# A change to a kernel

A Trainium2 kernel in raw Bass. Each change is traced through the code before it is run; then its result is given, and at the end why.

## The inputs

From the reference program:

~~~python
D_MODEL = 1024
BATCH = 1
SEQ = 512
DEPTH = 2
N_MEM = 256
NORM_EPS = 1e-6
ROPE_THETA = 500000.0
HEAD_DIM = 64
ROT_DIM = HEAD_DIM // 4
BLOCK = 128
LRU_WIDTH = D_MODEL
LRU_HEADS = 4
LRU_HEAD_DIM = LRU_WIDTH // LRU_HEADS
CONV_WIDTH = 4
LRU_C = 8.0
B_HEADS = 8
B_WIDTH = B_HEADS * HEAD_DIM
DILATED_PATTERN = ((128, 1), (512, 4), (2048, 16))
C_HEADS = 16
C_KV_HEADS = 2
C_WINDOW = 128
C_Q_WIDTH = C_HEADS * HEAD_DIM
C_KV_WIDTH = C_KV_HEADS * HEAD_DIM
C_QKV = C_Q_WIDTH + 2 * C_KV_WIDTH
XA_HEADS = 4
XA_HEAD_DIM = 128
XA_WIDTH = XA_HEADS * XA_HEAD_DIM
D_FF = -(-8 * D_MODEL // (3 * 256)) * 256
AB_IN = 2 * LRU_WIDTH + 3 * B_WIDTH
AB_SPLITS = (LRU_WIDTH, 2 * LRU_WIDTH, 2 * LRU_WIDTH + B_WIDTH, 2 * LRU_WIDTH + 2 * B_WIDTH)
AB_OUT = LRU_WIDTH + B_WIDTH
N_EVEN = (DEPTH + 1) // 2
N_ODD = DEPTH // 2
NEG = -1e30
kernel_name = "hybrid_rglru_dilated_swa_sink_block"
~~~

The reference program's inputs, by name, type and shape:

~~~text
x: float32 [1, 512, 1024]
mem: float32 [1, 256, 1024]
mix_norm: float32 [2, 1024]
ab_w_in: float32 [1, 1024, 3584]
lru_conv_w: float32 [1, 4, 1024]
lru_conv_b: float32 [1, 1024]
lru_wa: float32 [1, 4, 256, 256]
lru_ba: float32 [1, 4, 256]
lru_wx: float32 [1, 4, 256, 256]
lru_bx: float32 [1, 4, 256]
lru_lambda: float32 [1, 1024]
ab_w_out: float32 [1, 1536, 1024]
c_w_qkv: float32 [1, 1024, 1280]
c_b_qkv: float32 [1, 1280]
c_sinks: float32 [1, 16]
c_w_out: float32 [1, 1024, 1024]
c_b_out: float32 [1, 1024]
xa_norm: float32 [2, 1024]
xa_mem_norm: float32 [2, 1024]
xa_wq: float32 [2, 1024, 512]
xa_wkv: float32 [2, 1024, 1024]
xa_wo: float32 [2, 512, 1024]
ffn_norm: float32 [2, 1024]
ffn_w_gate_up: float32 [2, 1024, 5632]
ffn_w_down: float32 [2, 2816, 1024]
final_norm: float32 [1024]
~~~

## The kernel

This version passes the check below. Parts that the changes do not touch are left out, as marked.

~~~python
import concourse.bass as bass
from concourse import mybir
from contextlib import ExitStack
F32 = mybir.dt.float32
F32R = mybir.dt.float32r
ALU = mybir.AluOpType
ACT = mybir.ActivationFunctionType
AX = mybir.AxisListType
P = 128
T = 512
D = 1024
DB = D // P
# ... lines 13 to 27 left out
CHUNK = (12, 10)
PLAIN = 3
QUADS = (CHUNK[0] - 2 * PLAIN, CHUNK[1])
PAIRS0 = {(0, 0): PLAIN, (0, 1): CHUNK[0] // 2, (1, 0): 11 + PLAIN, (1, 1): 11 + CHUNK[0] // 2}
QUAD0 = {(0, 0): 0, (0, 1): QUADS[0], (1, 0): sum(QUADS), (1, 1): sum(QUADS) + QUADS[0]}
# ... lines 33 to 39 left out
for _l in (0, 1):
    if _l:
        STAGES += [("qkv_q0", 1, 4), ("qkv_kv", 1, 2), ("window", 2, 4), ("out1", 2, 4)]
    STAGES += [(f"xq{_l}", 1, 4), (f"xattn{_l}", 2, 2), (f"xo{_l}", 2, 2),
               (f"up{_l}0", PLAIN, 4), (f"quads{_l}0", QUADS[0], 0), (f"down{_l}0", 2, CHUNK[0] // 2),
               (f"quads{_l}1", QUADS[1], 0), (f"down{_l}1", 2, CHUNK[1] // 2)]
# ... lines 46 to 85 left out
def counts(lead, window):
    table, value = {}, 0
    for l in (0, 1):
        for c in (0, 1):
            order = [(0, i) for i in lead]
            for n in range(QUADS[c]):
                order += [(n + later, i) for later, i in window if n + later < QUADS[c]]
            for n, i in order:
                value += 1
                table[QUAD0[l, c] + n, i] = value
# ... lines 96 to 105 left out
def window_plan():
# ... lines 107 to 109 left out
    start = [sum(wide[:i]) for i in range(TB)]
    blocks = [[(i, j, start[i] + P * (j - first[i])) for i in c for j in range(first[i], i + 1)] for c in chunks]
    return dict(chunks=chunks, first=first, wide=wide, start=start, base=[start[c[0]] for c in chunks], blocks=blocks,
                c_wide=[P * len(b) for b in blocks], width=sum(wide))
# ... lines 114 to 119 left out
def trunk(nc, x, mem, w_in, w_gates, w_out0, w_qkv, w_out1, xa_wq, xa_wkv, xa_wo, w_gate_up, w_down,
          vectors, gains, mask0, mask1, rope_cos, rope_sin, identity, out):
    ctx = ExitStack()
    with ctx:
# ... lines 124 to 133 left out
        z_fh, z_fl = zone(4 * CHUNK[0] * T), zone(4 * CHUNK[0] * T)
# ... lines 135 to 144 left out
        f_hi = at("f_hi", [P, CHUNK[0], T], F32R, z_fh)
        f_lo = at("f_lo", [P, CHUNK[0], T], F32R, z_fl)
        lru_r = at("lru_r", [P, DB, T], F32, z_fh)
        lru_a = at("lru_a", [P, DB, T], F32, z_fl)
        mem_hi = [at("mem_hi0", [P, DB, M], F32R, z_y), f_hi[:, 8:12, :].rearrange("p a (b n) -> p (a b) n", n=M)]
        mem_lo = [at("mem_lo0", [P, DB, M], F32R, z_y + 8192), f_lo[:, 8:12, :].rearrange("p a (b n) -> p (a b) n", n=M)]
# ... lines 151 to 153 left out
        ff_u = at("ff_u", [P, 2, T], F32, z_y + 4096)
# ... lines 155 to 179 left out
        zf_hi, zf_lo = f_hi[:, 4:12, :], f_lo[:, 4:12, :]
# ... lines 181 to 234 left out
        AFTER_RUN = {UNIT0[f"down{l}{c}"] + j: (QUAD0[l, c] + QUADS[c], j) for l, c in runs() for j in range(SLOTS)}
# ... lines 236 to 263 left out
        s_ff_prod, s_ff_hi, s_ff_lo = sem("s_ff_prod"), sem("s_ff_hi"), sem("s_ff_lo")
# ... lines 265 to 269 left out
        s_q_silu, s_q_prod, s_q_hi = sem("s_quad_silu"), sem("s_quad_prod"), sem("s_quad_f_hi")
# ... lines 271 to 373 left out
        def _(sp):
# ... lines 375 to 382 left out
            def unit(u, parts):
# ... lines 384 to 390 left out
                for lo, hi, src in parts:
                    sp.dma_start(raw[:, u_static % SLOTS, :, lo:hi], src).then_inc(s_raw[u_static % SLOTS], 32 // len(parts))
# ... lines 393 to 408 left out
            def ff(l, c):
                f0 = sum(CHUNK[:c]) * P
                if c == 0:
                    u0 = UNIT0[f"up{l}0"]
# ... lines 413 to 418 left out
                for n in range(QUADS[c]):
                    q = QUAD0[l, c] + n
# ... lines 421 to 432 left out
                stream(f"down{l}{c}", w_down[l][f0:f0 + CHUNK[c] * P, :], CHUNK[c] // 2)
# ... lines 434 to 472 left out
                unit(UNIT0["mixer"] + Y_UNITS + j, [(0, 512, rows(xa_wkv[0], 2 * P * j, 0))])
            for l in (0, 1):
                if l:
                    sp.wait_ge(mx["s_scores"], 2 * STEPS)
                    sp.dma_start(m1[:], mask1).then_inc(s_mask, 16)
                    stream("qkv_q0", w_qkv, 4)
                    for j in range(2):
                        src = w_qkv[4 * P * j:4 * P * (j + 1), D:D + 256].rearrange("(a p) n -> p a n", p=P)
                        unit(UNIT0["qkv_kv"] + j, [(0, 256, src[:, 0:2, :]), (256, 512, src[:, 2:4, :])])
                    for i in range(Q_UNITS):
                        src = w_qkv[4 * P * (i % 2):4 * P * (i % 2 + 1), 512 + 256 * (i // 2):512 + 256 * (i // 2) + 256]
                        src = src.rearrange("(a p) n -> p a n", p=P)
                        if i == Q_UNITS - 1:
                            keys_rest()
                        unit(UNIT0["window"] + i, [(0, 256, src[:, 0:2, :]), (256, 512, src[:, 2:4, :])])
                    keys_turned()
                    for j in range(4):
                        unit(UNIT0["window"] + Q_UNITS + j, [(0, 512, rows(xa_wkv[1], 2 * P * j, 0))])
                stream(f"out{l}", (w_out0, w_out1)[l], (6, 4)[l], order=(OUT0_ROWS, None)[l])
                stream(f"xq{l}", xa_wq[l], 4)
                stream(f"xattn{l}", xa_wkv[l], 4, col0=512, count=1)
                stream(f"xo{l}", xa_wo[l], 2)
                if l == 0:
                    sp.wait_ge(ATTN["xattn0"]["s_filler"], MB)
                    sp.dma_start(mem_x1[:], mem.rearrange("(a p) n -> p a n", p=P)).then_inc(s_mem, 16)
                else:
                    sp.wait_ge(ATTN["xattn1"]["s_filler"], MB)
                    sp.dma_start(gain[:], gains).then_inc(s_vec, 16)
                ff(l, 0)
                ff(l, 1)
            assert seen[0] == UNITS
            for t in range(TB):
                for half in range(2):
                    c = slice(half * BANK, (half + 1) * BANK)
                    if (t, half) == (TB - 1, 0):
                        continue
                    sp.wait_ge(s_fin_o[half], t + 1)
                    sp.dma_start(out[t * P:(t + 1) * P, c], y_out[:, t, c]).then_inc(s_out, 16)
            sp.wait_ge(s_out, 128)
        @block.gpsimd
        def _(pool):
            def normalise(a, n):
                pool.wait_ge(a["s_rden"], n + 1)
                for i, (c, w) in enumerate(a["probs"]):
                    ins = pool.tensor_scalar(a["prob"][n % 3][:, c:c + w], a["prob"][n % 3][:, c:c + w],
                                             stat[:, n % 3, 4, i:i + 1], 1.0, ALU.mult, ALU.mult)
                ins.then_inc(a["s_prob"], 1)
            def normalise_pair(p, unit):
                pool.wait_ge(mx["s_rden"], p + 1)
                for e in range(2):
                    if e:
                        high(unit, unit + 1)
                    prob = mx["prob"][2 * p + e]
                    for i in range(TB):
                        c, w = mx["start"][i], P * (i + 1)
                        ins = pool.tensor_scalar(prob[:, c:c + w], prob[:, c:c + w],
                                                 stat0[:, p % 3, 4, TB * e + i:TB * e + i + 1], 1.0, ALU.mult, ALU.mult)
                    ins.then_inc(mx["s_prob"], 1)
            def normalise_window(p, e):
                pool.wait_ge(wn["s_rden"], p + 1)
                prob = wn["prob"][2 * p + e]
                for i in range(TB):
                    c, w = wn["start"][i], wn["wide"][i]
                    ins = pool.tensor_scalar(prob[:, c:c + w], prob[:, c:c + w],
                                             stat0[:, p % 3, 4, TB * e + i:TB * e + i + 1], 1.0, ALU.mult, ALU.mult)
                ins.then_inc(wn["s_prob"], 1)
            def high_part(u, slot, u_static=None):
                if u_static in AFTER_RUN:
                    quads, j = AFTER_RUN[u_static]
                    pool.wait_ge(s_p, DONE[quads - 1, (5, 6, 7, 4)[j]])
                pool.wait_ge(s_raw[slot], (u - slot + SLOTS) * (32 // SLOTS))
                pool.sem_inc(s_begun, 1)
                pool.tensor_scalar(w_hi[:, slot], raw[:, slot], 1.0, 1.0, ALU.mult, ALU.mult).then_inc(s_hi, 1)
            def high(u0, u1):
                while u0 < u1 and (u0 % SLOTS or u0 in AFTER_RUN):
                    high_part(u0, u0 % SLOTS, u0)
                    u0 += 1
                def body(i):
                    for j in range(SLOTS):
                        high_part(i * SLOTS + (u0 + j), j)
# ... lines 553 to 558 stand in the diff
            for s in range(STEPS + 2):
                if s % 3 == 0 and s:
                    normalise_pair(s // 3 - 1, first + s + 2)
                else:
                    high(first + s + 2, first + s + 3)
            at_unit = first + STEPS + 4
            for name in ("xattn0", "xattn1"):
                if name == "xattn1":
                    first = UNIT0["window"]
                    high(at_unit, first + 5)
                    normalise_window(0, 0)
                    high(first + 5, first + 6)
                    normalise_window(0, 1)
                    normalise_window(1, 0)
                    high(first + 6, first + 7)
                    normalise_window(1, 1)
                    high(first + 7, first + 8)
                    normalise_window(2, 0)
                    normalise_window(2, 1)
                    normalise_window(3, 0)
                    high(first + 8, first + 9)
                    normalise_window(3, 1)
                    normalise_window(4, 0)
                    normalise_window(4, 1)
                    normalise_window(5, 0)
                    normalise_window(5, 1)
                    high(first + 9, first + 10)
                    normalise_window(6, 0)
                    normalise_window(6, 1)
                    normalise_window(7, 0)
                    normalise_window(7, 1)
                    at_unit = first + 10
                first = UNIT0[name]
                high(at_unit, first + 4)
                for n in range(XH - 1):
                    normalise(ATTN[name], n)
                high(first + 4, first + 5)
                normalise(ATTN[name], XH - 1)
                high(first + 5, first + 8)
                at_unit = first + 8
# ... lines 599 to 604 stand in the diff
        def _(pe):
            def product(o, half, kk, c0, c1, rhi, rlo, start, stop, unit_starts):
                whi, wlo = w_hi[:, half, kk, c0:c1], w_lo[:, half, kk, c0:c1]
                ins = pe.matmul(o, whi, rhi, start=start, stop=False)
                if unit_starts:
                    ins.then_inc(s_used, 1)
                pe.matmul(o, whi, rlo, start=False, stop=False)
                return pe.matmul(o, wlo, rhi, start=False, stop=stop)
            def group(g_static, g, u0_static, u0, units, rhs, done, n=T, before=None, hook=None, first=0, last=None,
                      attention_told=False, only=False, hook_at=None):
                for j in range(first, units if last is None else last):
                    rows_first = before and not (only and j == units - 1)
                    order = [(m, kk) for kk in range(2) for m in range(4)] if rows_first else [
                        (m, kk) for m in range(4) for kk in range(2)]
                    if j == 0:
                        if g_static >= 2:
                            pe.wait_ge(s_free[g_static % 2], 4 * (g_static // 2) + (g - g_static) * 2)
                    if u0_static + j:
                        pe.wait_ge(s_lo, u0 + j + 1)
                    else:
                        pe.wait_ge(s_lo_first, 1)
                    half = (u0_static + j) % SLOTS
                    for x_, (m, kk) in enumerate(order):
                        k = 2 * j + kk
                        if k == 1 and m == 0 and u0_static == 0:
                            pe.wait_ge(s_lo, 1)
                        if before and m == 0:
                            before(k)
                        if hook and (j, x_) == (hook_at or (min(2, units - 1), 4)):
                            hook()
                        hi, lo = rhs(k)
                        ins = product(ps[:, bank(g_static, m), 0:n], half, kk, P * m, P * (m + 1), hi, lo,
                                      k == 0, k == 2 * units - 1, x_ == 0 and not (attention_told and j == 0))
                        if j == units - 1 and kk == 1:
                            ins.then_inc(done, 1)
            def stage(name, units, rhs, done, ready=None, norm=None, first=0):
                g0, u0, ng = GROUP0[name], UNIT0[name], GROUPS[name]
                hook = (lambda: (memory_sum if norm == "mem" else norm_sum)(norm, g0 + 1)) if norm else None
                group(g0, g0, u0, u0, units, rhs, done, before=ready, hook=hook, first=first, only=ng == 1,
                      hook_at={"mix0": (3, 2), "mem": (3, 4)}.get(norm))
                if norm == "mem":
                    pe.wait_ge(s_ms, 8)
                elif norm and ng > 1:
                    pe.wait_ge(s_rms, NORM[norm] + 1)
                if norm == "mix0":
                    pe.wait_ge(s_tok_rms, 1)
                rest, at_g, at_u = ng - 1, g0 + 1, u0 + units
                def body(i):
                    for s in range(2):
                        group(at_g + s, at_g + s + 2 * i, at_u + units * s, at_u + units * s + 2 * units * i,
                              units, rhs, done)
                if 2 * units % SLOTS == 0:
                    if rest // 2:
                        loop(pe, rest // 2, body)
                    if rest % 2:
                        group(at_g + rest - 1, at_g + rest - 1, at_u + units * (rest - 1),
                              at_u + units * (rest - 1), units, rhs, done)
                else:
                    for s in range(rest):
                        group(at_g + s, at_g + s, at_u + units * s, at_u + units * s, units, rhs, done)
            def ahead(name, units, rhs, done, ready, told=True):
                g0, u0 = GROUP0[name], UNIT0[name]
                return lambda j: group(g0, g0, u0, u0, units, rhs, done, before=ready, first=j, last=j + 1,
                                       attention_told=told)
            def norm_sum(norm, g):
                if norm in SPLIT:
                    pe.wait_ge(s_acl, SPLIT[norm] + 1)
                else:
                    pe.wait_ge(s_acc, NORM[norm] + 1)
                if g >= 2:
                    pe.wait_ge(s_free[g % 2], free_needed(g))
                if norm[:2] == "xa":
                    for t in range(TB):
                        ins = pe.matmul(ps[:, bank(g, 3), t:t + 1], acc[:, t * P:(t + 1) * P], ones[:, 0:1],
                                        start=True, stop=True)
                    ins.then_inc(s_sum, 1)
                    return
                if norm in SPLIT:
                    pe.matmul(ps[:, bank(g, 3), :], ones_r[:], acc_hi[:], start=True, stop=False)
                    pe.matmul(ps[:, bank(g, 3), :], ones_r[:], acc_lo[:], start=False, stop=True).then_inc(s_sum, 1)
# ... lines 685 to 701 left out
            def f(k):
                return f_hi[:, k, :], f_lo[:, k, :]
            def zf(k):
                return zf_hi[:, k, :], zf_lo[:, k, :]
            def quad_product(l, q, i, o, start):
                first_of_layer = q == QUAD0[l, 0]
# ... lines 708 to 717 left out
            def quads(l, c):
                g0, n_quads = GROUP0[f"quads{l}{c}"], QUADS[c]
                def home(n, i):
                    return ps[:, bank(g0 + n, i), 0:QHALF]
                def first_product(n):
                    pe.wait_ge(s_free[(g0 + n) % 2], free_needed(g0 + n))
                    quad_product(l, QUAD0[l, c] + n, 1, home(n, 0), True)
                first_product(0)
                for n in range(n_quads):
                    q = QUAD0[l, c] + n
# ... lines 728 to 736 left out
                    if n + 1 < n_quads:
# ... lines 738 to 952 left out
            for l in (0, 1):
# ... lines 954 to 1108 left out
                stage(f"up{l}0", 4, zf, s_ff, ready=z_ready(f"ffn{l}"), norm=f"ffn{l}")
                for c in range(2):
                    quads(l, c)
                    tiles = D_FF // P * l + sum(CHUNK[:c])
                    if (l, c) != (1, 1):
                        stage(f"down{l}{c}", CHUNK[c] // 2, f, s_done,
                              ready=lambda k: pe.wait_ge(s_ff_lo, tiles + 2 * (k // 2) + 2))
            last_g, last_u, last_units = GROUP0["down11"], UNIT0["down11"], CHUNK[1] // 2
# ... lines 1117 to 1122 left out
            def rows_of_unit(half, j, t):
# ... lines 1124 to 1126 left out
                for kk in range(2):
                    k = 2 * j + kk
                    if half == 0 and t == 0:
                        pe.wait_ge(s_ff_lo, D_FF // P + CHUNK[0] + 2 * j + 2)
                    fh, fl = f_hi[:, k, P * t:P * (t + 1)], f_lo[:, k, P * t:P * (t + 1)]
# ... lines 1132 to 1136 left out
                    ins = pe.matmul(o, fl, whi, start=False, stop=k == CHUNK[1] - 1, skip_group_check=True)
# ... lines 1138 to 1151 left out
        def _(dve):
# ... lines 1153 to 1155 left out
            def low_part(u, u_static):
                slot = u_static % SLOTS
                dve.wait_ge(s_hi, u + 1)
                dve.tensor_tensor(w_lo[:, slot], raw[:, slot], w_hi[:, slot].bitcast(F32), ALU.subtract).then_inc(s_lo, 1)
            def low_to(u1):
                for u in range(told[0], min(u1, UNITS)):
                    low_part(u, u)
                told[0] = max(told[0], min(u1, UNITS))
            def first_low(half):
                dve.wait_ge(s_hi, 1)
                dve.tensor_tensor(w_lo[:, 0, half], raw[:, 0, half], w_hi[:, 0, half].bitcast(F32),
                                  ALU.subtract).then_inc((s_lo_first, s_lo)[half], 1)
            def residual(norm, done, bias=None, group0=0, norm_next=True, units=(), between=None):
                turn = split_turns(*units) if done else {}
                to_hi, to_lo = (zf_hi, zf_lo) if norm[:3] == "ffn" else (z_hi, z_lo)
                def low(m):
                    dve.wait_ge(s_zh, NORM[norm] * DB + m + 1)
                    dve.scalar_tensor_tensor(to_lo[:, m, :], h[:, m, :], v(f"g_{norm}", m), to_hi[:, m, :].bitcast(F32),
                                             ALU.mult, ALU.subtract).then_inc(s_zl, 1)
# ... lines 1175 to 1208 left out
                if norm_next and norm in SPLIT:
                    dve.wait_ge(s_ach, SPLIT[norm] + 1)
                    dve.tensor_tensor(acc_lo[:], acc[:], acc_hi[:].bitcast(F32), ALU.subtract).then_inc(s_acl, 1)
# ... lines 1212 to 1242 left out
            def memory_low(l, tiles=range(DB)):
                for m in tiles:
                    dve.wait_ge(s_mh, DB * l + m + 1)
                    dve.scalar_tensor_tensor(mem_lo[l][:, m, :], (mem_x0, mem_x1)[l][:, m, :], v(f"g_mem{l}", m),
                                             mem_hi[l][:, m, :].bitcast(F32), ALU.mult, ALU.subtract).then_inc(s_ml, 1)
# ... lines 1248 to 1252 left out
            def keys_low(l):
                for b in range(2):
                    dve.wait_ge(s_xh, 8 * l + b + 1)
                    dve.tensor_tensor(mk_lo[:, 2 * b:2 * b + 2, :], mk[:, 2 * b:2 * b + 2, :],
                                      mk_hi[:, 2 * b:2 * b + 2, :].bitcast(F32), ALU.subtract).then_inc(s_xl, 1)
            def values_low(a, l, t):
                dve.wait_ge(s_xh, 8 * l + 6 + t + 1)
                dve.scalar_tensor_tensor(mv_lo[:, t, :], ps[:, a["o_banks"][t], :], small[:, t:t + 1],
                                         mv_hi[:, t, :].bitcast(F32), ALU.mult, ALU.subtract).then_inc(s_xl, 1)
            def query_low(l, t):
                g = GROUP0[f"xq{l}"]
                dve.wait_ge(s_xh, 8 * l + 2 + t + 1)
                dve.tensor_tensor(qx_lo[:, t, :], ps[:, bank(g, t), :], qx_hi[:, t, :].bitcast(F32), ALU.subtract).then_inc(s_xl, 1)
            def output(a, tile, k):
                dve.wait_ge(a["s_o_hi"], tile + 1)
                dve.tensor_tensor(f_lo[:, k, :], ps[:, a["o_banks"][tile % 2], :], f_hi[:, k, :].bitcast(F32),
                                  ALU.subtract).then_inc(a["s_o_lo"], 1)
            def attention(a, l):
# ... lines 1271 to 1283 left out
                def turned(n):
                    if n >= 3:
                        dve.wait_ge(a["s_head"], n - 2)
                    for half in range(2):
                        dve.wait_ge(s_pth, 2 * XH * l + 2 * n + half + 1)
                        c, t0 = slice(BANK * half, BANK * (half + 1)), (a["bank"](4) + half) * BANK
                        dve.tensor_tensor(a["prob_tl"][n % 3][:, c], flat[:, t0:t0 + BANK],
                                          a["prob_th"][n % 3][:, c].bitcast(F32), ALU.subtract).then_inc(a["s_pt"], 1)
# ... lines 1292 to 1345 left out
            def conv_low(m):
                dve.wait_ge(s_xch, m + 1)
                dve.tensor_tensor(f_lo[:, m, :], xc[:, m, :], f_hi[:, m, :].bitcast(F32), ALU.subtract).then_inc(s_xcl, 1)
# ... lines 1349 to 1412 left out
            def rec_low(m):
                dve.wait_ge(s_rech, m + 1)
                dve.tensor_tensor(f_lo[:, m, :], xc[:, m, :], f_hi[:, m, :].bitcast(F32), ALU.subtract).then_inc(s_recl, 1)
# ... lines 1416 to 1493 left out
            for l in (0, 1):
# ... lines 1495 to 1623 left out
                residual(f"ffn{l}", f"xo{l}", group0=GROUP0[f"xo{l}"],
                         units=(UNIT0[f"xo{l}"] + 2, UNIT0[f"up{l}0"]))
                one_over_rms(f"ffn{l}")
                up0, g0 = UNIT0[f"up{l}0"], GROUP0[f"up{l}0"]
# ... lines 1628 to 1631 left out
                        dve.wait_ge(s_ff, 4 * n + p + 1)
                        dve.tensor_tensor(ff_g[:, p, :], ps[:, bank(g0 + i, p), :], rstd[:], ALU.mult).then_inc(s_ff_gate, 1)
                def plain_up(i):
                    n = PLAIN * l + i
                    for p in range(2):
                        dve.wait_ge(s_ff, 4 * n + p + 3)
                        dve.tensor_tensor(ff_u[:, p, :], ps[:, bank(g0 + i, 2 + p), :], rstd[:], ALU.mult).then_inc(s_ff_up, 1)
                    dve.wait_ge(s_ff_gate, 2 * n + 2)
                    dve.wait_ge(s_ff_up, 2 * n + 2)
                    dve.nop().then_inc(s_free[(g0 + i) % 2], 4)
                def plain_product(i):
                    n = PLAIN * l + i
                    for p in range(2):
                        dve.wait_ge(s_ff_silu, 2 * n + p + 1)
                        dve.tensor_tensor(ff_u[:, p, :], ff_g[:, p, :], ff_u[:, p, :], ALU.mult).then_inc(s_ff_prod, 1)
                def plain_low(i):
                    n = PLAIN * l + i
                    for p in range(2):
                        dve.wait_ge(s_ff_hi, 2 * n + p + 1)
                        dve.tensor_tensor(f_lo[:, 2 * i + p, :], ff_u[:, p, :], f_hi[:, 2 * i + p, :].bitcast(F32),
                                          ALU.subtract).then_inc(s_ff_lo, 1)
                def z_scaled(tiles):
                    for m in tiles:
                        to = zq[:, 0:2, m, :] if m < 4 else zq[:, 2:4, m - 4, :]
                        src = h[:, m, :].rearrange("p (a n) -> p a n", a=2)
                        by = rstd[:].rearrange("p (a n) -> p a n", a=2)
                        dve.scalar_tensor_tensor(to, src, v(f"g_ffn{l}", m), by, ALU.mult, ALU.mult).then_inc(s_zs, 1)
                def z_sum(to, x, y, op):
                    def wide(i):
                        return zq[:, i].rearrange("p a n -> p (a n)")
                    dve.tensor_tensor(wide(to), wide(x), wide(y), op).then_inc(s_zs, 1)
                def z_low(kinds):
                    for i in kinds:
                        dve.wait_ge(s_zqh, 7 * l + Z_HIGHS.index(i) + 1)
                        dve.tensor_tensor(zq_lo[:, Z_SLOT[i]].rearrange("p a n -> p (a n)"),
                                          zq[:, Z_SLOT[i]].rearrange("p a n -> p (a n)"),
                                          zq_hi[:, i - 1].rearrange("p a n -> p (a n)").bitcast(F32),
                                          ALU.subtract).then_inc(s_zql, 1)
                def weight_sum(q, i):
                    if q >= 2:
                        dve.wait_ge(s_p, DONE[q - 2, (5, 6, 7, 4)[i - 1]])
                    if i == 1:
                        dve.wait_ge(s_qraw[2 * (q % 2)], 32 * (q // 2 + 1))
                        x, y = quad_block(q, 1, 2), quad_block(q, 1, 1)
                    elif i == 2:
                        dve.wait_ge(s_qraw[2 * (q % 2) + 1], 32 * (q // 2 + 1))
                        dve.wait_ge(s_v, SUMMED[q, 1])
                        x, y = quad_block(q, 2, 2), quad_v[:, q % 2, 0]
                    elif i == 3:
                        x, y = quad_block(q, 2, 2), quad_block(q, 1, 2)
                    else:
                        dve.wait_ge(s_v, SUMMED[q, 2])
                        x, y = quad_block(q, 2, 1), quad_v[:, q % 2, 1]
                    dve.tensor_tensor(quad_v[:, q % 2, i - 1], x, y, ALU.subtract).then_inc(s_v, 1)
                def weight_low(q, i):
                    dve.wait_ge(s_wh, HIGH[q, i])
                    dve.tensor_tensor(kind_lo(q, i), kind_full(q, i), kind_hi(i).bitcast(F32), ALU.subtract).then_inc(s_wl, 1)
                def quad_begin(q):
                    weight_sum(q, 1)
                    weight_low(q, 1)
                    weight_sum(q, 2)
                    weight_sum(q, 4)
                    weight_sum(q, 3)
                    weight_low(q, 5)
                    weight_low(q, 2)
                def quads(c, rest):
                    qg, n_quads = GROUP0[f"quads{l}{c}"], QUADS[c]
                    down0 = UNIT0[f"down{l}{c}"]
                    def home(n, i):
                        return ps[:, bank(qg + n, i), 0:QHALF]
                    def free(n):
                        q = QUAD0[l, c] + n
                        if n % 2 == 0:
                            dve.wait_ge(s_q_silu, 3 * (q // 2) + 3)
                        else:
                            dve.wait_ge(s_q_prod, 3 * (q // 2) + 3)
                        dve.wait_ge(s_c, 3 * q + 2)
                        dve.nop().then_inc(s_free[(qg + n) % 2], 4)
                    def product_h1(n):
                        r = (QUAD0[l, c] + n) // 2
# ... lines 1712 to 1723 stand in the diff
                        if n and not up:
                            product_h1(n - 1)
                        weight_low(q, 6)
                        if more:
                            weight_sum(q + 1, 1)
                            weight_low(q + 1, 1)
# ... lines 1730 to 1739 stand in the diff
                        if more:
                            weight_sum(q + 1, 2)
                        weight_low(q, 7)
                        if more:
                            weight_sum(q + 1, 4)
                            weight_sum(q + 1, 3)
                        weight_low(q, 4)
                        dve.wait_ge(s_p, DONE[q, 3])
                        dve.wait_ge(s_cp, COPIED[q, "u2"])
                        dve.tensor_tensor(ff[:, 1, 0:QHALF], home(n, 2), copied["u2"][:], ALU.add).then_inc(s_c, 1)
                        if more:
                            weight_low(q + 1, 5)
                            weight_low(q + 1, 2)
                        else:
                            low_to(down0 + 1)
                        dve.wait_ge(s_cp, COPIED[q, "u3"])
                        dve.tensor_tensor(ff[:, 1, QHALF:], copied["u3"][:], copied["c5"][:], ALU.add).then_inc(s_c, 1)
                        if up:
                            r = q // 2
                            dve.wait_ge(s_c, 3 * q + 3)
                            dve.wait_ge(s_q_silu, 3 * r + 2)
# ... lines 1761 to 1771 stand in the diff
                z_scaled(range(4))
                plain_product(0)
                plain_low(0)
                low_to(up0 + 8)
                z_scaled(range(4, DB))
                dve.wait_ge(s_zs, 12 * l + DB)
                z_sum(4, 1, 3, ALU.add)
                z_sum(6, 0, 1, ALU.subtract)
                dve.wait_ge(s_zs, 12 * l + DB + 1)
                z_sum(5, 4, 0, ALU.subtract)
                low_to(up0 + 9)
                dve.wait_ge(s_zs, 12 * l + DB + 3)
                z_sum(7, 2, 5, ALU.subtract)
                low_to(up0 + 10)
                dve.wait_ge(s_zs, 12 * l + DB + 4)
                z_low(Z_LOWS[:1])
                plain_gate(1)
                low_to(up0 + 11)
                plain_up(1)
                plain_product(1)
                z_low(Z_LOWS[1:2])
                plain_low(1)
                low_to(up0 + 12)
                z_low(Z_LOWS[2:])
                quad_begin(QUAD0[l, 0])
                def rest_of_plain():
                    plain_gate(2)
                    plain_up(2)
                    plain_product(2)
                    plain_low(2)
                quads(0, rest_of_plain)
                down0 = UNIT0[f"down{l}0"]
                residual("mix1", f"down{l}0", group0=GROUP0[f"down{l}0"], norm_next=False,
                         units=(down0 + CHUNK[0] // 2, down0 + CHUNK[0]), between=lambda: quad_begin(QUAD0[l, 1]))
                quads(1, lambda: None)
                down0 = UNIT0[f"down{l}1"]
                if l == 0:
                    residual("mix1", "down01", group0=GROUP0["down01"], units=(down0 + CHUNK[1] // 2, down0 + CHUNK[1]))
            last_g, last_u = GROUP0["down11"], UNIT0["down11"]
            low_to(last_u + 7)
            dve.wait_ge(s_vec, 32)
            for t in range(TB):
                dve.wait_ge(s_sq, len(NORMS) * DB + t + 1)
                dve.tensor_tensor(y_out[:, t, 0:BANK], ps[:, bank(last_g, t), :], gain[:, 0:BANK], ALU.mult).then_inc(s_gained, 1)
            low_to(last_u + 8)
            dve.tensor_scalar(small[:, 8:12], small[:, 0:4], 1.0 / D, EPS, ALU.mult, ALU.add).then_inc(s_mean, 1)
            low_to(last_u + 10)
            for t in range(TB):
                dve.wait_ge(s_rms, len(NORMS) + t + 1)
                dve.reciprocal(small[:, 16 + t:17 + t], small[:, 12 + t:13 + t]).then_inc(s_rstd, 1)
                dve.wait_ge(s_rstd, len(NORMS) + t + 1)
                dve.scalar_tensor_tensor(y_out[:, t, BANK:], ps[:, bank(last_g + 1, t), :], small[:, 16 + t:17 + t],
                                         gain[:, BANK:], ALU.mult, ALU.mult).then_inc(s_fin_o[1], 1)
        @block.scalar
        def _(act):
            def residual(norm):
                def high(dst, m):
                    act.activation(dst[:, m, :], h[:, m, :], ACT.Identity, scale=v(f"g_{norm}", m)).then_inc(s_zh, 1)
                if norm != "mix0":
                    act.activation(root[:], v("eps"), ACT.Sqrt)
                to_hi = zf_hi if norm[:3] == "ffn" else z_hi
                for m in range(DB):
                    if norm == "mix0":
                        act.wait_ge(s_x1 if m == 1 else s_x[m // 2], 16)
                    else:
                        act.wait_ge(s_h, (NORM[norm] - 1) * DB + m + 1)
                    high(to_hi, m)
                    if m >= 2:
                        act.wait_ge(s_zl, NORM[norm] * DB + m)
                    act.activation(sq[:, m % 2, :], h[:, m, :], ACT.Square).then_inc(s_sq, 1)
                if norm == "mix0":
                    memory_squares()
                if norm in SPLIT:
                    act.wait_ge(s_acc, NORM[norm] + 1)
                    act.activation(acc_hi[:], acc[:], ACT.Copy).then_inc(s_ach, 1)
                act.wait_ge(s_sum, NORM[norm] + 1)
                if norm[:2] == "xa":
                    act.activation(rms_q[:, TB:], ps[:, rms_bank[norm], 0:TB], ACT.Sqrt, bias=v("eps"),
                                   scale=1.0 / D).then_inc(s_rms, 1)
                    return
# ... lines 1852 to 1858 left out
            for l in (0, 1):
                rms_bank[f"xa{l}"] = bank(GROUP0[f"xq{l}"] + 1, 3)
                rms_bank[f"ffn{l}"] = bank(GROUP0[f"up{l}0"] + 1, 3)
# ... lines 1862 to 1876 left out
            def output(a, tile, k):
                act.wait_ge(a["s_head"], tile + 1)
                act.activation(f_hi[:, k, :], ps[:, a["o_banks"][tile % 2], :], ACT.Copy).then_inc(a["s_o_hi"], 1)
# ... lines 1880 to 1934 left out
            for m0_ in (0, 4):
                for i in range(5):
# ... lines 1937 to 1941 left out
                    if i >= 1:
                        act.wait_ge(s_xc, m)
                        act.activation(f_hi[:, m - 1, :], xc[:, m - 1, :], ACT.Copy).then_inc(s_xch, 1)
# ... lines 1945 to 1991 left out
            def rec_high(m):
                act.wait_ge(s_rec, m + 1)
                act.activation(f_hi[:, m, :], xc[:, m, :], ACT.Copy).then_inc(s_rech, 1)
# ... lines 1995 to 2029 left out
            for l in (0, 1):
# ... lines 2031 to 2141 left out
                def plain_high(i):
                    n = PLAIN * l + i
                    for p in range(2):
                        act.wait_ge(s_ff_prod, 2 * n + p + 1)
                        act.activation(f_hi[:, 2 * i + p, :], ff_u[:, p, :], ACT.Copy).then_inc(s_ff_hi, 1)
# ... lines 2147 to 2153 left out
                def weight_high(c, n, i):
                    q = QUAD0[l, c] + n
# ... lines 2156 to 2165 left out
                def quads(c, rest):
                    qg, n_quads = GROUP0[f"quads{l}{c}"], QUADS[c]
                    def home(n, i):
                        return ps[:, bank(qg + n, i), 0:QHALF]
                    def copy(n, name, product, i, left):
                        q = QUAD0[l, c] + n
# ... lines 2172 to 2178 left out
                    def f_high(n, part):
                        r = (QUAD0[l, c] + n) // 2
                        tile = 2 * (PAIRS0[l, c] - 11 * l - sum(CHUNK[:c]) // 2 + n // 2)
                        act.wait_ge(s_q_prod, 3 * r + part + 1)
                        dst = (f_hi[:, tile + 1, :], f_hi[:, tile, 0:QHALF], f_hi[:, tile, QHALF:])[part]
                        src = (ff_u[:, 1, :], ff_u[:, 0, 0:QHALF], ff_u[:, 0, QHALF:])[part]
                        act.activation(dst, src, ACT.Copy).then_inc(s_q_hi, 1)
                    copy(0, "c1", 1, 0, 1)
                    for n in range(n_quads):
                        q, up, more = QUAD0[l, c] + n, n % 2, n + 1 < n_quads
                        if up:
# ... lines 2190 to 2194 left out
                        if n and not up:
# ... lines 2196 to 2207 left out
                        if not up:
# ... lines 2209 to 2211 left out
                        if not up:
# ... lines 2213 to 2216 left out
                        if up:
                            f_high(n, 0)
                            f_high(n, 1)
                    f_high(n_quads - 1, 2)
# ... lines 2221 to 2312 left out
~~~

## The check

Each version is built for the chip and then run in the instruction-level simulator with its race detector on. The run must end, and the outputs must be finite and agree with the reference within bounds. A version can fail by a data race, a semaphore race, a deadlock, NaN or inf, wrong values, a read of memory that it has not written, or a refusal by the build. The simulator fills memory that was never written with NaN and refuses most reads of bytes that still belong to an earlier tile. The race detector takes semaphore waits and drains, with what follows from them, as order. Queue order serves between TensorE's matmuls and transposes, except in the row-tile case below; on another engine it does not order a compute instruction's write after an earlier compute instruction's read, whatever the distance. It also counts as data races, when nothing orders them, two engines on one PSUM bank and 32-partition quadrant, reads included; two matmuls from different row tiles of one tiling mode into one bank and quadrant; and two Pool instructions in which different Q7 cores both read or both write the same 16 partitions, the cores being counted from each operand's start partition. A wait on an engine's compute instruction covers its earlier compute instructions. Most reads of SBUF or PSUM bytes last written under another tensor's name are refused, padding included.

## Change 1, to the kernel above

~~~diff
--- before.py
+++ after.py
@@ -553,6 +553,15 @@
                 loop(pool, (u1 - u0) // SLOTS, body)
                 for u in range(u0 + (u1 - u0) // SLOTS * SLOTS, u1):
                     high_part(u, u % SLOTS)
+            def f_low(l, c):
+                for n in range(1, QUADS[c], 2):
+                    r, tile = (QUAD0[l, c] + n) // 2, 2 * (PAIRS0[l, c] - 11 * l - sum(CHUNK[:c]) // 2 + n // 2)
+                    if n == 1 and c == 0:
+                        pool.wait_ge(s_ff_lo, 2 * PAIRS0[l, c])
+                    for p, hi in ((1, 1), (0, 3)):
+                        pool.wait_ge(s_q_hi, 3 * r + hi)
+                        pool.tensor_tensor(f_lo[:, tile + p, :], ff_u[:, p, :], f_hi[:, tile + p, :].bitcast(F32),
+                                           ALU.subtract).then_inc(s_ff_lo, 1)
             at_unit = 0
             first = UNIT0["mixer"]
             high(at_unit, first + 2)
@@ -599,6 +608,7 @@
                 l = int(name[-1])
                 for c in range(2):
                     high(at_unit, UNIT0[f"down{l}{c}"])
+                    f_low(l, c)
                     at_unit = UNIT0[f"down{l}{c}"]
             high(at_unit, UNITS)
         @block.tensor
@@ -1712,12 +1722,6 @@
                         dve.wait_ge(s_q_silu, 3 * r + 3)
                         dve.wait_ge(s_p, DONE[QUAD0[l, c] + n, 4])
                         dve.tensor_tensor(ff_u[:, 0, QHALF:], ff_g[:, 0, QHALF:], home(n, 0), ALU.mult).then_inc(s_q_prod, 1)
-                    def f_low(n, p):
-                        r = (QUAD0[l, c] + n) // 2
-                        tile = 2 * (PAIRS0[l, c] - 11 * l - sum(CHUNK[:c]) // 2 + n // 2) + p
-                        dve.wait_ge(s_q_hi, 3 * r + (1 if p else 3))
-                        dve.tensor_tensor(f_lo[:, tile, :], ff_u[:, p, :], f_hi[:, tile, :].bitcast(F32),
-                                          ALU.subtract).then_inc(s_ff_lo, 1)
                     for n in range(n_quads):
                         q, up, more = QUAD0[l, c] + n, n % 2, n + 1 < n_quads
                         ff = ff_u if up else ff_g
@@ -1730,10 +1734,10 @@
                         weight_low(q, 3)
                         if n:
                             free(n - 1)
-                        if n and not up:
-                            f_low(n - 1, 0)
                         if n == 0:
                             rest()
+                        if up and n > 1:
+                            dve.wait_ge(s_ff_lo, 2 * (PAIRS0[l, c] + n // 2))
                         dve.wait_ge(s_p, DONE[q, 2])
                         dve.wait_ge(s_cp, COPIED[q, "c1"])
                         dve.tensor_tensor(ff[:, 0, 0:QHALF], home(n, 1), copied["c1"][:], ALU.add).then_inc(s_c, 1)
@@ -1761,11 +1765,9 @@
                             dve.tensor_tensor(ff_u[:, 1, :], ff_g[:, 1, :], ff_u[:, 1, :], ALU.mult).then_inc(s_q_prod, 1)
                             dve.tensor_tensor(ff_u[:, 0, 0:QHALF], ff_g[:, 0, 0:QHALF], ff_u[:, 0, 0:QHALF],
                                               ALU.mult).then_inc(s_q_prod, 1)
-                            f_low(n, 1)
                     product_h1(n_quads - 1)
                     free(n_quads - 1)
                     low_to(down0 + 2)
-                    f_low(n_quads - 1, 0)
                 plain_gate(0)
                 low_to(up0 + 7)
                 plain_up(0)
~~~

### Trace

1. The diff, hunk by hunk.
 - Pool helper: adds `f_low(l, c)`, which loops over odd quads, waits on `s_ff_lo` once for c == 0 and on `s_q_hi` twice per pair, reads `ff_u` and `f_hi`, writes `f_lo`, and increments `s_ff_lo`.
 - Pool main line: calls `f_low(l, c)` after `high(at_unit, UNIT0[f"down{l}{c}"])` and before the next `high`.
 - DVE: deletes the local `f_low(n, p)` with its `s_q_hi` waits.
 - DVE, quad loop: deletes `f_low(n - 1, 0)` on even n. Adds `dve.wait_ge(s_ff_lo, 2 * (PAIRS0[l, c] + n // 2))` for odd n > 1.
 - DVE, end of an odd quad and end of the run: deletes `f_low(n, 1)` and `f_low(n_quads - 1, 0)`.

2. Constants. `CHUNK = (12, 10)` and `PLAIN = 3`, so `QUADS = (12 - 6, 10) = (6, 10)`. `PAIRS0` is 3, 6, 14, 17 for (0,0), (0,1), (1,0), (1,1). `QUAD0` is 0, 6, 16, 22. Run (0,0) has odd quads n = 1, 3, 5 with r = 0, 1, 2. Run (0,1) has n = 1..9 with r = 3..7.

3. Tile indices of the new Pool loop. For (0,0), n = 1: tile = 2 * (3 - 0 - 0 + 0) = 6. For n = 3 it is 8, and for n = 5 it is 10, so tiles 6 to 11 of 12 are covered. For (0,1): 2 * (6 - 0 - 6 + n // 2) gives 0 to 8, so tiles 0 to 9. For (1,0): 2 * (14 - 11 - 0) = 6. ACT's `f_high` uses the same expression, and each `f_hi` half is waited for: part 0 at 3r + 1, parts 1 and 2 at 3r + 3. The indices are in bounds.

4. Operand legality. `pool.tensor_tensor` reads `ff_u` and `f_hi` and writes `f_lo`. The first two are shown as SBUF tensors through `at(...)`, and `f_lo` likewise. The Trainium skill bars GpSimd from PSUM, and no PSUM operand appears. All three start at partition 0, so each Q7 core stays on its own 16 partitions.

5. Does Pool overtake the `s_ff_lo` counting? For (0,0) Pool first waits for 6, which `plain_low(0..2)` on DVE supplies (3 pairs of 2). The run then brings 8, 10, 12. Run (0,1) brings 22. Layer 1 waits for 28 = 22 + 6. DVE's plain increments of layer 1 follow the down products, whose last `ready` wait in layer 0 is tiles + 2 * 4 + 2 = 12 + 10 = 22. The totals agree.

6. Is `ff_u` protected from reuse? The old DVE order placed the low subtraction of pair n - 1 ahead of the next odd quad's writes to `ff_u`. With Pool reading, a cross-engine wait is needed. At n = 3 of (0,0) the new wait is 2 * (3 + 1) = 8, which counts Pool's two subtractions for n = 1. At n = 5 it is 10. That wait stands before `dve.tensor_tensor(ff[:, 0, 0:QHALF], ...)` with `ff = ff_u`. Between runs, n = 1 of c = 1 has no such wait, but run 0's down stage, whose last wait is `s_ff_lo` at 12, feeds the residual that DVE finishes before `quads(1, ...)`. The write-after-read is closed there.

7. Can Pool now stall while another engine needs a weight unit from it? The Pool order for (0,0) is: `high(at_unit, UNIT0["down00"])`, `f_low(0, 0)`, then `high(UNIT0["down00"], UNIT0["down01"])`. The upper bound is exclusive (`while u0 < u1`, `range(..., u1)`), so unit `UNIT0["down00"]` is not split before `f_low(0, 0)` has been issued to the end. The quads stage is listed with 0 units (`("quads{_l}0", QUADS[0], 0)`) and up with 3 groups of 4, so down0 = up0 + 12.

8. DVE's need for that unit. In the quad loop, after `weight_low(q, 4)` and the `u2` sum, the printed lines are `if more: ... else: low_to(down0 + 1)`. For (0,0), `more` is false at n = 5. DVE has previously run `low_to(up0 + 12)`, so `told[0]` is up0 + 12 = down0. The call therefore runs `low_part(down0, down0)`, which issues `dve.wait_ge(s_hi, u + 1)` with u = down0. `s_hi` is incremented once per `high_part`, so the value down0 + 1 requires Pool to have finished unit down0.

9. Does DVE reach its part of Pool's pending wait first? Pool at n = 5 has r = 2 and waits `s_q_hi >= 3 * 2 + 1 = 7`. ACT's seventh increment is `f_high(5, 0)`, which waits `s_q_prod >= 3 * 2 + 1 = 7`. On DVE, the increments for pair 0 and pair 1 total 6: two from the `if up` block and one from `product_h1` each. The seventh is `dve.tensor_tensor(ff_u[:, 1, :], ff_g[:, 1, :], ff_u[:, 1, :], ALU.mult).then_inc(s_q_prod, 1)` in the `if up` block of n = 5. That block stands after `low_to(down0 + 1)` in the same loop body.

10. The chain at n = 5 closes on itself:
 - DVE waits for `s_hi >= down0 + 1`.
 - Pool can supply it only after `f_low(0, 0)`, where it waits for `s_q_hi >= 7`.
 - ACT can supply that only after `s_q_prod >= 7`.
 - DVE supplies that only after its own `s_hi` wait.

 Could the earlier trips relieve it? Pool's n = 1 waits (1 and 3) and n = 3 waits (4 and 6) are met: `product_h1(n - 1)` on even n gives the third and sixth product. Pool therefore does arrive at n = 5 and stops there.

11. Was the old order free of this? There, Pool went straight on to `high_part(down0)`, whose `AFTER_RUN` wait is `s_p` at `DONE[quads - 1, 5]`, a TensorE count and not a DVE product of the last pair. The cycle comes from placing all of `f_low(l, c)` ahead of the down units. The same shape recurs for c = 1 at n = 9 and in layer 1, but is never reached.

12. Remaining removed waits. The deleted DVE lines carried only `s_q_hi` waits. Those reappear on Pool, where the moved subtractions need them.

13. Weighing. Index arithmetic, semaphore totals and buffer reuse all close. The wait cycle among DVE, Pool and ACT at the last quad of run (0,0) depends on program order alone and so should hold on every schedule. The forecast is a deadlock in layer 0's first quads run, before any output is written.

Verdict before the run: it deadlocks (chance of passing: 3 in 100).

### Result

The version deadlocked.

~~~text
DeadlockException: Deadlock detected!
simulate(): machine quiescent with 12 timeline(s) still parked — deadlock:
  Core 0: DVE waits for PL, PL waits for ACT, ACT waits for DVE.
  The program has branches, so an instruction said to be still to come may never run.
  Core 0: DVE is stuck at I-10906 (TensorTensor, kernel.py:1169): s_weight_hi (Sem115) is 72 and must be >= 73. PL I-1053 (TensorScalarPtr, kernel.py:545) would add 1, but comes 3 instructions after I-1047, where PL is stuck; 53 more instructions would add to it.
  Core 0: PL is stuck at I-1047 (TensorTensor, kernel.py:563): s_quad_f_hi (Sem144) is 6 and must be >= 7. ACT I-13680 (Activation, kernel.py:2187) would add 1, but ACT is stuck at it; 41 more instructions would add to it.
  Core 0: ACT is stuck at I-13680 (Activation, kernel.py:2187): s_quad_prod (Sem143) is 6 and must 
~~~

## Trying a fix

Step 10 found it: DVE's s_weight_hi at 72, needing 73, is unit down0; Pool's s_quad_f_hi at 6 needs 7; ACT's s_quad_prod is 6, its bound cut off. Splitting down0 just before the last pair's f_low opens the cycle in all four runs.

~~~diff
--- before.py
+++ after.py
@@ -554,6 +554,6 @@
                 for u in range(u0 + (u1 - u0) // SLOTS * SLOTS, u1):
                     high_part(u, u % SLOTS)
-            def f_low(l, c):
-                for n in range(1, QUADS[c], 2):
+            def f_low(l, c, odd):
+                for n in odd:
                     r, tile = (QUAD0[l, c] + n) // 2, 2 * (PAIRS0[l, c] - 11 * l - sum(CHUNK[:c]) // 2 + n // 2)
                     if n == 1 and c == 0:
@@ -608,7 +608,10 @@
                 l = int(name[-1])
                 for c in range(2):
-                    high(at_unit, UNIT0[f"down{l}{c}"])
-                    f_low(l, c)
-                    at_unit = UNIT0[f"down{l}{c}"]
+                    down0 = UNIT0[f"down{l}{c}"]
+                    high(at_unit, down0)
+                    f_low(l, c, range(1, QUADS[c] - 2, 2))
+                    high(down0, down0 + 1)
+                    f_low(l, c, range(QUADS[c] - 1, QUADS[c]))
+                    at_unit = down0 + 1
             high(at_unit, UNITS)
         @block.tensor
~~~

Pool splits down0 after pairs n = 1, 3 (1 to 7 for c = 1), which DVE's s_ff_lo waits need, and before the last pair. The last products precede low_to(down0 + 2), so Pool's remaining waits are met. A separate high call keeps the AFTER_RUN wait, and the counts stay 12, 22, 34, 44. The risk left is a race behind the deadlock, since the zones and the ACT loop are only partly printed; passing is likely. Chance of passing: 86 in 100.

The patched version passed the check.

The run confirms the order for all four runs of quads and shows no second fault; the patched version was not run on a chip. This cures the fault and keeps on Pool every subtraction that the change moved there. It gives up some freedom: the last pair's subtractions now queue behind unit down0's split and its waits. Leaving that pair's subtractions on DVE, as before the change, would be another place to mend, but gives up part of the change.

## Why change 1 failed

The rule: an in-order engine must issue what its feeder, directly or through other engines, needs from it to produce the feed before it waits for that feed. In the passing kernel `low_to(down0 + 1)` was safe, since Pool had no `f_low` and went straight on to the unit.

A chip would hang too, since the waits can never be met; the Trainium skill's page on debugging hangs lists unsatisfiable semaphore waits as a cause. Not run on a chip.

The trace in hindsight. Steps 8 to 10 decided it and hold: they name the three waits of the message.

The result settles that Pool passes its n = 1 and n = 3 waits, as step 10 held. Step 11's description of the `AFTER_RUN` wait on `s_p` as a TensorE count rests on left-out lines. The failing version never reached the later runs of step 11; the patched version ran them with the same split and passed. The pass also agrees with steps 5 and 6 on the `s_ff_lo` counts and the reuse of `ff_u`.

To carry over. When work moves from one in-order engine to another, list what the receiving engine now does later, and check that the engine feeding the moved work does not wait for one of those later items before it produces the feed.
